# A change to a kernel

A Trainium2 kernel in Tile. Each change is traced through the code before it is run; then its result is given, and at the end why.

## The inputs

From the reference program:

~~~python
D_MODEL = 1024
BATCH = 1
SEQ = 1024
DEPTH = 1
D_MIX = D_MODEL
SB_HEADS = 8
SB_HEAD_DIM = 64
D_SB = SB_HEADS * SB_HEAD_DIM
D_RG = D_MIX - D_SB
RG_BLOCKS = 8
RG_BLOCK_DIM = D_RG // RG_BLOCKS
CONV_WIDTH = 4
RG_C = 8.0
D_IN_PROJ = 3 * D_SB + 2 * D_RG
Q_BLOCK = 128
PEER_HEADS = 8
PEER_N_KEYS = 128
PEER_N_EXPERTS = PEER_N_KEYS * PEER_N_KEYS
PEER_D_KEY = 256
PEER_HALF = PEER_D_KEY // 2
PEER_TOPK = 16
TOKEN_CHUNK = 128
EPS = 1e-6
kernel_name = "hymba_stickbreak_rglru_peer"
_drawn_inputs = setup_inputs
def setup_inputs(seed: int = 0) -> dict:
    key = jax.random.key(seed)
    ks = jax.random.split(key, 24)
    f32 = jnp.float32
    def nrm(k, shape, scale):
        return jax.random.normal(k, shape, f32) * scale
    def gain(k, shape):
        return 1.0 + 0.02 * jax.random.normal(k, shape, f32)
    u_a = jax.random.uniform(ks[11], (DEPTH, D_RG), f32, 0.9, 0.999)
    a_base = u_a ** (1.0 / RG_C)
    rg_lambda = jnp.log(a_base) - jnp.log1p(-a_base)
    return {
        "x": jax.random.normal(ks[0], (BATCH, SEQ, D_MODEL), f32),
        "norm_mix": gain(ks[1], (DEPTH, D_MODEL)),
        "w_in": nrm(ks[2], (DEPTH, D_MODEL, D_IN_PROJ), D_MODEL ** -0.5),
        "q_norm": gain(ks[3], (DEPTH, SB_HEAD_DIM)),
        "k_norm": gain(ks[4], (DEPTH, SB_HEAD_DIM)),
        "conv_w": nrm(ks[5], (DEPTH, CONV_WIDTH, D_RG), CONV_WIDTH ** -0.5),
        "conv_b": nrm(ks[6], (DEPTH, D_RG), 0.01),
        "rg_w_a": nrm(ks[7], (DEPTH, RG_BLOCKS, RG_BLOCK_DIM, RG_BLOCK_DIM), RG_BLOCK_DIM ** -0.5),
        "rg_b_a": nrm(ks[8], (DEPTH, D_RG), 0.01),
        "rg_w_x": nrm(ks[9], (DEPTH, RG_BLOCKS, RG_BLOCK_DIM, RG_BLOCK_DIM), RG_BLOCK_DIM ** -0.5),
        "rg_b_x": nrm(ks[10], (DEPTH, D_RG), 0.01),
        "rg_lambda": rg_lambda,
        "out_norm_sb": gain(ks[12], (DEPTH, D_SB)),
        "out_norm_rg": gain(ks[13], (DEPTH, D_RG)),
        "w_out": nrm(ks[14], (DEPTH, D_MIX, D_MODEL), D_MIX ** -0.5),
        "norm_ffn": gain(ks[15], (DEPTH, D_MODEL)),
        "peer_w_query": nrm(ks[16], (DEPTH, D_MODEL, PEER_HEADS, PEER_D_KEY), D_MODEL ** -0.5),
        "peer_sub_keys": nrm(ks[17], (DEPTH, PEER_HEADS, 2, PEER_N_KEYS, PEER_HALF), PEER_HALF ** -0.5),
        "peer_u": nrm(ks[18], (DEPTH, PEER_N_EXPERTS, D_MODEL), D_MODEL ** -0.5),
        "peer_v": nrm(ks[19], (DEPTH, PEER_N_EXPERTS, D_MODEL), PEER_HEADS ** -0.5),
    }
def setup_inputs(seed=0):
    import zlib
    import numpy as np
    out = dict(_drawn_inputs(seed))
    spreads = {}
    factors = {'q_norm': 4.887,
     'k_norm': 5.635,
     'rg_b_a': 24.264,
     'rg_b_x': 8.0,
     'out_norm_sb': 10.563,
     'out_norm_rg': 10.247,
     'norm_ffn': 10.064}
    for name, (base, spread) in spreads.items():
        noise = np.random.default_rng([zlib.crc32(name.encode()), seed]).standard_normal(out[name].shape)
        drawn = base * np.exp(spread * noise) if base else spread * noise
        out[name] = __import__('jax').numpy.asarray(drawn.astype(out[name].dtype))
    for name, factor in factors.items():
        out[name] = (out[name] * factor).astype(out[name].dtype)
    return out
~~~

## The kernel

This version passes the check below.

~~~python
from contextlib import ExitStack
import concourse.bass as bass
import concourse.tile as tile
from concourse import mybir
from concourse._compat import with_exitstack
F32 = mybir.dt.float32
F32R = mybir.dt.float32r
BF16 = mybir.dt.bfloat16
I32 = mybir.dt.int32
U32 = mybir.dt.uint32
AF = mybir.ActivationFunctionType
OP = mybir.AluOpType
AX = mybir.AxisListType
PSUM = bass.MemoryType.PSUM
P = 128
S = 1024
D = 1024
DK = D // P
H = 8
HD = 64
EPS = 1e-6
NEG = -3.0e38
TOPK = 16
NSLOT = 128
NT = S // P
NA = 6
NBUF = 6
NDT = 4
TB = 32
GE = 4
V_GMIX, V_QG, V_KG, V_CW, V_CB, V_BA, V_BX, V_LAM = 0, 8, 9, 10, 26, 30, 34, 38
N_VEC = 42
@with_exitstack
def layer(ctx, tc, x, w_in, w_out, w_q, vecs, rows, rga, rgx, skT, eu, ev, euT, out,
          groups=((0, 1, 2, 3), (4, 5, 6, 7)), dbg=None):
    nc = tc.nc
    dbg = dbg or {}
    cp = ctx.enter_context(tc.tile_pool(name="consts", bufs=1, side="left"))
    gat = ctx.enter_context(tc.tile_pool(name="gat", bufs=1, side="left"))
    actp = ctx.enter_context(tc.tile_pool(name="actp", bufs=1, side="left"))
    wp = ExitStack()
    pp = ExitStack()
    wk = wp.enter_context(tc.tile_pool(name="wk", bufs=1, side="right"))
    sp_ = ExitStack()
    keep = sp_.enter_context(tc.tile_pool(name="keep", bufs=1, side="right"))
    vec = cp.tile([P, N_VEC], F32, name="vec")
    nc.sync.dma_start(vec, vecs)
    sb_row = cp.tile([P, 512], F32, name="sb_row")
    nc.sync.dma_start(sb_row, rows[0:1, D:D + 512].to_broadcast([P, 512]))
    rg_g = cp.tile([P, 4], F32, name="rg_g")
    nc.sync.dma_start(rg_g, rows[0, D + 512:D + 1024].rearrange("(k p) -> p k", p=P))
    wab = []
    for nm, src in (("wa", rga), ("wx", rgx)):
        w = cp.tile([P, 4, P], F32, name=nm)
        nc.vector.memset(w, 0.0)
        for s in range(2):
            nc.sync.dma_start(w[s * 64:(s + 1) * 64, :, s * 64:(s + 1) * 64], src[s * 64:(s + 1) * 64])
        wab.append(w)
    ji = cp.tile([P, P], I32, name="ji")
    nc.gpsimd.iota(ji, pattern=[[1, P]], base=0, channel_multiplier=-1)
    ident = cp.tile([P, P], F32, name="ident")
    nc.vector.tensor_scalar(ident, ji, 0.0, None, op0=OP.is_equal)
    ident_b = cp.tile([P, P], BF16, name="ident_b")
    nc.vector.tensor_scalar(ident_b, ji, 0.0, None, op0=OP.is_equal)
    cmask = cp.tile([P, P], BF16, name="cmask")
    nc.vector.tensor_scalar(cmask, ji, 0.0, -1.0e30, op0=OP.is_ge, op1=OP.mult)
    ones = cp.tile([P, P], F32, name="ones")
    nc.vector.memset(ones, 1.0)
    zero = cp.tile([P, 1], F32, name="zero")
    nc.vector.memset(zero, 0.0)
    eps = cp.tile([P, 1], F32, name="eps")
    nc.vector.memset(eps, EPS)
    i16 = cp.tile([P, 16], BF16, name="i16")
    ii16 = cp.tile([P, 16], I32, name="ii16")
    nc.gpsimd.iota(ii16, pattern=[[1, 16]], base=0, channel_multiplier=0)
    nc.vector.tensor_copy(i16, ii16)
    iof = cp.tile([P, P], F32, name="iof")
    ioi = cp.tile([P, P], I32, name="ioi")
    nc.gpsimd.iota(ioi, pattern=[[1, P]], base=0, channel_multiplier=0)
    nc.vector.tensor_copy(iof, ioi)
    qkg = cp.tile([P, 2], F32, name="qkg")
    nc.vector.tensor_scalar(qkg[:, 0:1], vec[:, V_QG:V_QG + 1], 0.125, None, op0=OP.mult)
    nc.vector.tensor_copy(qkg[:, 1:2], vec[:, V_KG:V_KG + 1])
    lam = vec[:, V_LAM:V_LAM + 4]
    sp = cp.tile([P, 4, 4], F32, name="sp")
    nc.scalar.activation(sp[:, 0], lam, AF.Abs)
    nc.scalar.activation(sp[:, 1], sp[:, 0], AF.Exp, scale=-1.0)
    nc.scalar.activation(sp[:, 2], sp[:, 1], AF.Ln, bias=ones[:, 0:1])
    nc.vector.tensor_scalar(sp[:, 3], lam, -1.0, 0.0, op0=OP.mult, op1=OP.max)
    cs = cp.tile([P, 2, 4], F32, name="cs")
    nc.vector.tensor_tensor(cs[:, 1], sp[:, 2], sp[:, 3], op=OP.add)
    nc.vector.tensor_scalar(cs[:, 0], cs[:, 1], -8.0, None, op0=OP.mult)
    nc.vector.tensor_scalar(cs[:, 1], cs[:, 1], 8.0, None, op0=OP.mult)
    kT = keep.tile([P, 4, S], F32, name="kT")
    vt = keep.tile([P, NT, 512], F32, name="vt")
    xr_tail = keep.tile([P, 4, 3], F32, name="xr_tail")
    nc.vector.memset(xr_tail, 0.0)
    hs_tail = keep.tile([P, 4, 1], F32, name="hs_tail")
    nc.vector.memset(hs_tail, 0.0)
    ps = pp.enter_context(tc.tile_pool(name="ps", bufs=1, space=PSUM))
    gw = sp_.enter_context(tc.tile_pool(name="gw", bufs=1, side="right"))
    stream = sp_.enter_context(tc.tile_pool(name="stream", bufs=1, side="right"))
    dr = ctx.enter_context(tc.tile_pool(name="dr", bufs=1, space=bass.MemoryType.DRAM))
    x1d = [dr.tile([P, D], F32, name=f"x1d{i}") for i in range(NT)]
    h2d = [dr.tile([P, D], F32, name=f"h2d{i}") for i in range(NT)]
    def bank(name, tag="mm", bufs=4):
        return ps.tile([P, 512], F32, tag=tag, name=name, bufs=bufs)
    def big(name, cols=D, dtype=F32):
        return wk.tile([P, cols], dtype, tag="A", name=name, bufs=NA)
    def half(name, cols=512):
        return wk.tile([P, cols], F32, tag="B", name=name, bufs=NBUF)
    def split(hi, lo, src):
        nc.scalar.activation(hi, src, AF.Copy)
        nc.vector.tensor_tensor(lo, src, hi.bitcast(F32), op=OP.subtract)
    def stream_w(w, c0, nc_, k0, nk, name):
        raw = stream.tile([P, nk, nc_], F32, tag="wraw", name=name + "r", bufs=2)
        nc.sync.dma_start(raw, w[k0 * P:(k0 + nk) * P, c0:c0 + nc_].rearrange("(k p) n -> p k n", p=P))
        hi = stream.tile([P, nk, nc_], F32R, tag="whi", name=name + "h", bufs=2)
        lo = stream.tile([P, nk, nc_], F32R, tag="wlo", name=name + "l", bufs=2)
        split(hi, lo, raw)
        return hi, lo
    def rstd_of(ss, n):
        nc.scalar.activation(ss, ss, AF.Sqrt, scale=1.0 / n, bias=eps[:ss.shape[0], 0:1])
        nc.vector.reciprocal(ss, ss)
    def mm3(dst, a, b, first=True, last=True):
        n = len(a)
        i = 0
        for u, v in ((1, 0), (0, 1), (0, 0)):
            for k in range(n):
                nc.tensor.matmul(dst, a[k][u], b[k][v], start=first and i == 0, stop=last and i == 3 * n - 1)
                i += 1
    def tokens_mm(act, tiles_n, w, c0, name):
        acc = [bank(name) for _ in range(tiles_n)]
        for q in range(2):
            wh, wl = stream_w(w, c0, 256, 4 * q, 4, name)
            wr = [(wh[:, k, :], wl[:, k, :]) for k in range(4)]
            for i in range(tiles_n):
                al = [(act[0][:, 4 * q + k, i * P:(i + 1) * P], act[1][:, 4 * q + k, i * P:(i + 1) * P]) for k in range(4)]
                mm3(acc[i][:, :256], al, wr, first=q == 0, last=q == 1)
        return acc
    def chans_mm(act, T, w, c0, name):
        wh, wl = stream_w(w, c0, P, 0, DK, name)
        dst = bank(name)
        mm3(dst[:, :T], [(wh[:, k, :], wl[:, k, :]) for k in range(DK)],
            [(act[0][:, k, :], act[1][:, k, :]) for k in range(DK)])
        return dst
    def norm_T(xt, row, act, t, k0, nk, h):
        n = nk * P
        ss = wk.tile([P, 1], F32, tag="ss", name="ss", bufs=6)
        sq = big("sq")
        nc.scalar.activation(sq[:, :n], xt, AF.Square, accum_out=ss)
        rstd_of(ss, n)
        nc.vector.scalar_tensor_tensor(h, xt, ss, row, op0=OP.mult, op1=OP.mult)
        for c in range(nk // 4):
            pt = ps.tile([P, 4, P], F32, tag="tp", name="pt", bufs=2)
            for k in range(4):
                nc.tensor.transpose(pt[:, k, :], h[:, (4 * c + k) * P:(4 * c + k + 1) * P], ident)
            d = slice(k0 + 4 * c, k0 + 4 * c + 4)
            split(act[0][:, d, t * P:(t + 1) * P], act[1][:, d, t * P:(t + 1) * P], pt)
    topk_out = {}
    def group(g, tiles):
        n = len(tiles)
        T = n * P
        t0 = tiles[0] * P
        act = [actp.tile([P, DK, T], F32R, tag=f"act{i}", name=f"act{i}") for i in range(2)]
        org = gw.tile([P, 4, T], F32, name="org")
        qT = gw.tile([P, 4, T], F32, name="qT")
        mix_row = big("mix_row")
        nc.sync.dma_start(mix_row, rows[0:1, 2 * D:3 * D].to_broadcast([P, D]))
        for i, tl in enumerate(tiles):
            xt = big("xt")
            nc.sync.dma_start(xt, x[tl * P:(tl + 1) * P, :])
            norm_T(xt, mix_row, act, i, 0, 8, big("hrow"))
        for c in (2, 3, 0, 1, 4, 5):
            isv, isk, cc = c >= 4, c // 2 == 1, c % 2
            acc = tokens_mm(act, n, w_in, c * 256, "pq")
            if isv:
                for i, tl in enumerate(tiles):
                    nc.scalar.activation(vt[:, tl, cc * 256:(cc + 1) * 256], acc[i][:, :256], AF.Copy)
                continue
            st = wk.tile([P, n * 4], F32, tag="qkst", name="qkst", bufs=2)
            raw = big("qkraw").rearrange("p (a c) -> p a c", c=256)
            for i in range(n):
                sq = half("qksq")
                nc.scalar.activation(sq[:, :256], acc[i][:, :256], AF.Square)
                nc.scalar.activation(raw[:, i, :], acc[i][:, :256], AF.Copy)
                nc.vector.tensor_reduce(st[:, 4 * i:4 * i + 4], sq[:, :256].rearrange("p (h d) -> p h d", d=HD), axis=AX.X, op=OP.add)
            rstd_of(st, HD)
            rv = raw[:, :n, :].rearrange("p a (h d) -> p (a h) d", d=HD)
            nc.vector.tensor_tensor(rv, rv, st[:, :, None].to_broadcast([P, n * 4, HD]), op=OP.mult)
            dst, off = (kT, t0) if isk else (qT, 0)
            for i in range(n):
                pt = ps.tile([P, 4, P], F32, tag="tp", name="pt", bufs=2)
                for k in range(2):
                    nc.tensor.transpose(pt[:, k, :], raw[:, i, k * P:(k + 1) * P], ident)
                nc.scalar.activation(dst[:, 2 * cc:2 * cc + 2, off + i * P:off + (i + 1) * P], pt[:, 0:2, :], AF.Copy,
                                     scale=qkg[:, int(isk):int(isk) + 1])
        for e in range(4):
            px = chans_mm(act, T, w_in, 1536 + e * P, "px")
            xrg = wk.tile([P, 3 + T], F32, tag="xrg", name="xrg", bufs=2)
            nc.vector.tensor_copy(xrg[:, 0:3], xr_tail[:, e, :])
            nc.scalar.activation(xrg[:, 3:], px[:, :T], AF.Copy)
            nc.vector.tensor_copy(xr_tail[:, e, :], xrg[:, T:T + 3])
            pg = chans_mm(act, T, w_in, 2048 + e * P, "pg")
            gg = half("gg")
            nc.scalar.activation(gg[:, :T], pg[:, :T], AF.Gelu_apprx_tanh)
            xc = half("xc")[:, :T]
            nc.vector.tensor_scalar(xc, xrg[:, 0:T], vec[:, V_CW + 4 * e:V_CW + 4 * e + 1], vec[:, V_CB + e:V_CB + e + 1],
                                    op0=OP.mult, op1=OP.add)
            for j in range(1, 4):
                nc.vector.scalar_tensor_tensor(xc, xrg[:, j:j + T], vec[:, V_CW + 4 * e + j:V_CW + 4 * e + j + 1], xc,
                                               op0=OP.mult, op1=OP.add)
            gates = []
            for wgt, vb, nm in ((wab[0], V_BA, "r"), (wab[1], V_BX, "i")):
                pa = bank("pa")
                nc.tensor.matmul(pa[:, :T], wgt[:, e, :], xc, start=True, stop=True)
                gt = half("gate" + nm)[:, :T]
                nc.scalar.activation(gt, pa[:, :T], AF.Sigmoid, bias=vec[:, vb + e:vb + e + 1])
                gates.append(gt)
            r, ig = gates
            th = half("th")[:, :T]
            nc.scalar.activation(th, r, AF.Tanh, scale=cs[:, 1, e:e + 1])
            a = half("a")[:, :T]
            nc.scalar.activation(a, r, AF.Exp, scale=cs[:, 0, e:e + 1])
            nc.scalar.activation(r, a, AF.Square)
            nc.vector.scalar_tensor_tensor(th, r, 1.0, th, op0=OP.add, op1=OP.mult)
            nc.scalar.activation(th, th, AF.Sqrt)
            nc.vector.tensor_tensor(ig, ig, xc, op=OP.mult)
            nc.vector.tensor_tensor(ig, ig, th, op=OP.mult)
            nc.vector.tensor_tensor_scan(xc, a, ig, hs_tail[:, e, :], op0=OP.mult, op1=OP.add)
            nc.vector.tensor_copy(hs_tail[:, e, :], xc[:, T - 1:T])
            nc.vector.tensor_tensor(org[:, e, :], xc, gg[:, :T], op=OP.mult)
        for i, tl in enumerate(tiles):
            N = (tl + 1) * P
            osb = half("osb")
            for h in range(H):
                pr, pp = h // 2, slice((h % 2) * HD, (h % 2) * HD + HD)
                be, om, pc = big("be"), big("om"), big("pc")
                for c0 in range(0, N, 512):
                    w = min(512, N - c0)
                    z = bank("z")
                    diag = c0 + w == N
                    nc.tensor.matmul(z[:, :w], qT[pp, pr, i * P:(i + 1) * P], kT[pp, pr, c0:c0 + w], start=True, stop=not diag)
                    if diag:
                        nc.tensor.matmul(z[:, w - P:w], ident_b, cmask, start=False, stop=True)
                    nc.scalar.activation(be[:, c0:c0 + w], z[:, :w], AF.Sigmoid)
                    nc.scalar.activation(om[:, c0:c0 + w], z[:, :w], AF.Sigmoid, scale=-1.0)
                nc.vector.memset(pc[:, N - 1:N], 1.0)
                nc.vector.tensor_tensor_scan(pc[:, N - 2::-1], om[:, N - 1:0:-1], zero.to_broadcast([P, N - 1]), 1.0,
                                             op0=OP.mult, op1=OP.add)
                nc.vector.tensor_tensor(be[:, :N], be[:, :N], pc[:, :N], op=OP.mult)
                wT = big("wT").rearrange("p (j q) -> p j q", q=P)
                for j0 in range(0, tl + 1, 4):
                    m = min(4, tl + 1 - j0)
                    pt = ps.tile([P, 4, P], F32, tag="tp", name="pt", bufs=2)
                    for j in range(m):
                        nc.tensor.transpose(pt[:, j, :], be[:, (j0 + j) * P:(j0 + j + 1) * P], ident)
                    nc.scalar.activation(wT[:, j0:j0 + m, :], pt[:, :m, :], AF.Copy)
                po = bank("po", "po", 2)
                for j in range(tl + 1):
                    nc.tensor.matmul(po[:, :HD], wT[:, j, :], vt[:, j, h * HD:(h + 1) * HD], start=j == 0, stop=j == tl)
                nc.scalar.activation(osb[:, h * HD:(h + 1) * HD], po[:, :HD], AF.Copy)
            norm_T(osb, sb_row, act, i, 0, 4, osb)
        pn = bank("pn")
        for e in range(4):
            sq = half("rsq")[:, :T]
            nc.scalar.activation(sq, org[:, e, :], AF.Square)
            nc.tensor.matmul(pn[:, :T], ones, sq, start=e == 0, stop=e == 3)
        rr = half("rr")[:, :T]
        nc.scalar.activation(rr, pn[:, :T], AF.Sqrt, scale=1.0 / 512, bias=eps[:, 0:1])
        nc.vector.reciprocal(rr, rr)
        for e in range(4):
            nc.vector.scalar_tensor_tensor(org[:, e, :], org[:, e, :], rg_g[:, e:e + 1], rr, op0=OP.mult, op1=OP.mult)
            split(act[0][:, 4 + e, :], act[1][:, 4 + e, :], org[:, e, :])
        x1 = []
        for i, tl in enumerate(tiles):
            t = big("x1")
            nc.sync.dma_start(t, x[tl * P:(tl + 1) * P, :])
            x1.append(t)
        for c in range(4):
            acc = tokens_mm(act, n, w_out, c * 256, "pm")
            for i in range(n):
                d = x1[i][:, c * 256:(c + 1) * 256]
                nc.vector.tensor_tensor(d, acc[i][:, :256], d, op=OP.add)
        ffn_row = big("ffn_row")
        nc.sync.dma_start(ffn_row, rows[0:1, 0:D].to_broadcast([P, D]))
        for i, tl in enumerate(tiles):
            nc.sync.dma_start(x1d[tl], x1[i])
            h2 = big("h2")
            norm_T(x1[i], ffn_row, act, i, 0, 8, h2)
            nc.sync.dma_start(h2d[tl], h2)
        tv = [wk.tile([P, 16, 16], F32, tag="tv", name="tv", bufs=n) for _ in range(n)]
        ti = [wk.tile([P, 16, 16], U32, tag="ti", name="ti", bufs=n) for _ in range(n)]
        for hp in range(16):
            pq = chans_mm(act, T, w_q, hp * P, "pqq")
            qq = half("qq")
            nc.scalar.activation(qq[:, :T], pq[:, :T], AF.Copy)
            skh = wk.tile([P, P], F32, tag="skh", name="skh", bufs=2)
            nc.sync.dma_start(skh, skT[:, hp, :])
            sc = bank("sc")
            for i in range(n):
                nc.tensor.matmul(sc[:, i * P:(i + 1) * P], qq[:, i * P:(i + 1) * P], skh, start=True, stop=True)
            ssb = half("ssb")
            nc.scalar.activation(ssb[:, :T], sc[:, :T], AF.Copy)
            for i in range(n):
                sx = ssb[:, i * P:(i + 1) * P]
                for r in range(2):
                    v8 = tv[i][:, hp, 8 * r:8 * r + 8]
                    nc.vector.max(v8, sx)
                    nc.vector.max_index(ti[i][:, hp, 8 * r:8 * r + 8], v8, sx)
                    if r == 0:
                        nc.vector.match_replace(sx, v8, sx, NEG)
        for i, tl in enumerate(tiles):
            ca = big("cand")[:, :640].rearrange("p (h a b) -> p h a b", h=8, a=10)
            nc.vector.memset(ca, NEG)
            s1, s2 = tv[i][:, 0::2, :], tv[i][:, 1::2, :]
            def outer(dst, a0, na, nb):
                sh = [P, 8, na, nb]
                if na == 1:
                    nc.vector.tensor_tensor(dst, s1[:, :, a0:a0 + 1].to_broadcast([P, 8, nb]), s2[:, :, 0:nb], op=OP.add)
                elif nb == 1:
                    nc.vector.tensor_tensor(dst, s1[:, :, a0:a0 + na], s2[:, :, 0:1].to_broadcast([P, 8, na]), op=OP.add)
                else:
                    nc.vector.tensor_tensor(dst, s1[:, :, a0:a0 + na, None].to_broadcast(sh), s2[:, :, None, 0:nb].to_broadcast(sh), op=OP.add)
            outer(ca[:, :, 0:2, :].rearrange("p h a b -> p h (a b)"), 0, 1, 16)
            outer(ca[:, :, 2, :], 1, 1, 8)
            outer(ca[:, :, 3, 0:5], 2, 1, 5)
            outer(ca[:, :, 4, 0:4], 3, 1, 4)
            outer(ca[:, :, 5, 0:3], 4, 1, 3)
            outer(ca[:, :, 6:9, 0:2], 5, 3, 2)
            outer(ca[:, :, 9, :], 8, 8, 1)
            bv = wk.tile([P, 8, 16], F32, tag="bv", name="bv", bufs=2)
            bi = wk.tile([P, 8, 16], U32, tag="bi", name="bi", bufs=2)
            for h in range(8):
                cx = ca[:, h].rearrange("p a b -> p (a b)")
                for r in range(2):
                    v8 = bv[:, h, 8 * r:8 * r + 8]
                    nc.vector.max(v8, cx)
                    nc.vector.max_index(bi[:, h, 8 * r:8 * r + 8], v8, cx)
                    if r == 0:
                        nc.vector.match_replace(cx, v8, cx, NEG)
            ri = wk.tile([P, 2, 8, 16], I32, tag="ri", name="ri", bufs=1)
            bii = bi.bitcast(I32)
            nc.vector.tensor_scalar(ri[:, 0], bii, 3, None, op0=OP.logical_shift_right)
            nc.vector.tensor_scalar(ri[:, 1], bii, 7, None, op0=OP.bitwise_and)
            fr = big("fr").rearrange("p (s h k) -> p s h k", s=8, h=8)
            nc.vector.tensor_scalar(fr[:, 0], ri[:, 0], -1.0, 0.0, op0=OP.add, op1=OP.max)
            nc.vector.scalar_tensor_tensor(fr[:, 1], ri[:, 0], 9.0, ri[:, 1], op0=OP.is_equal, op1=OP.mult)
            nc.vector.tensor_scalar(fr[:, 2], ri[:, 0], 1.0, 8.0, op0=OP.is_equal, op1=OP.mult)
            nc.vector.tensor_tensor(fr[:, 3], ri[:, 1], fr[:, 1], op=OP.subtract)
            ab = wk.tile([P, 2, 8, 16], BF16, tag="ab", name="ab", bufs=1)
            nc.vector.tensor_tensor(ab[:, 0], fr[:, 0], fr[:, 1], op=OP.add)
            nc.vector.tensor_tensor(ab[:, 1], fr[:, 2], fr[:, 3], op=OP.add)
            tb = wk.tile([P, 8, 2, 16], BF16, tag="tb", name="tb", bufs=1)
            nc.vector.tensor_copy(tb, ti[i].rearrange("p (h s) k -> p h s k", s=2))
            ij = gat.tile([P, 2, 8, 16], F32, tag="ij", name="ij", bufs=n)
            for s in range(2):
                oh = big("oh", 2048, BF16).rearrange("p (h a b) -> p h a b", h=8, a=16)
                sh = [P, 8, 16, 16]
                nc.vector.tensor_tensor(oh.rearrange("p h a b -> p (h a) b"), ab[:, s].rearrange("p h k -> p (h k)")[:, :, None].to_broadcast([P, 128, 16]),
                                        i16[:, None, :].to_broadcast([P, 128, 16]), op=OP.is_equal)
                nc.vector.tensor_tensor(oh, oh, tb[:, :, s, None, :].to_broadcast(sh), op=OP.mult)
                nc.vector.tensor_reduce(ij[:, s].rearrange("p h k -> p (h k)"), oh.rearrange("p h a b -> p (h a) b"), axis=AX.X, op=OP.add)
            idx = gat.tile([P, NSLOT], I32, tag="idx", name="idx", bufs=NT)
            nc.vector.scalar_tensor_tensor(idx, ij[:, 0].rearrange("p h k -> p (h k)"), 128.0, ij[:, 1].rearrange("p h k -> p (h k)"),
                                           op0=OP.mult, op1=OP.add)
            gtl = gat.tile([P, 8, 16], F32, tag="g", name="g", bufs=NT)
            nc.vector.tensor_tensor(gtl, bv, bv[:, :, 0:1].to_broadcast([P, 8, 16]), op=OP.subtract)
            nc.scalar.activation(gtl, gtl, AF.Exp)
            gs = wk.tile([P, 8], F32, tag="gs", name="gs", bufs=2)
            nc.vector.tensor_reduce(gs, gtl, axis=AX.X, op=OP.add)
            nc.vector.reciprocal(gs, gs)
            nc.vector.tensor_tensor(gtl, gtl, gs[:, :, None].to_broadcast([P, 8, 16]), op=OP.mult)
            topk_out[tl] = (idx, gtl, ij)
            if "x1" in dbg:
                nc.sync.dma_start(dbg["x1"][tl * P:(tl + 1) * P, :], x1[i])
                nc.sync.dma_start(dbg["idx"][tl * P:(tl + 1) * P, :], idx)
                nc.sync.dma_start(dbg["g"][tl * P:(tl + 1) * P, :], gtl.rearrange("p h k -> p (h k)"))
        return act
    NB = 16
    def gather_tile(tl, pools):
        idx, gtl, _ = topk_out[tl]
        gf = gtl.rearrange("p h k -> p (h k)")
        y = pools[-1].tile([P, D], F32, tag="y", name="y", bufs=1)
        nc.sync.dma_start(y, x1d[tl])
        h2 = pools[-1].tile([P, D], F32, tag="h2", name="h2", bufs=1)
        nc.sync.dma_start(h2, h2d[tl])
        for b in range(NSLOT // NB):
            sl = slice(b * NB, (b + 1) * NB)
            dots = gat.tile([P, NB], F32, tag="dots", name="dots", bufs=3)
            for s in range(b * NB, (b + 1) * NB):
                u = pools[s % len(pools)].tile([P, D], F32, tag="u", name="u", bufs=2)
                nc.gpsimd.indirect_dma_start(out=u, out_offset=None, in_=eu, in_offset=bass.IndirectOffsetOnAxis(ap=idx[:, s:s + 1], axis=0))
                nc.vector.scalar_tensor_tensor(u, u, 1.0, h2, op0=OP.mult, op1=OP.mult, accum_out=dots[:, s - b * NB:s - b * NB + 1])
            nc.scalar.activation(dots, dots, AF.Gelu_apprx_tanh)
            nc.vector.tensor_tensor(dots, dots, gf[:, sl], op=OP.mult)
            for s in range(b * NB, (b + 1) * NB):
                v = pools[s % len(pools)].tile([P, D], F32, tag="v", name="v", bufs=2)
                nc.gpsimd.indirect_dma_start(out=v, out_offset=None, in_=ev, in_offset=bass.IndirectOffsetOnAxis(ap=idx[:, s:s + 1], axis=0))
                nc.vector.scalar_tensor_tensor(y, v, dots[:, s - b * NB:s - b * NB + 1], y, op0=OP.mult, op1=OP.add)
        nc.sync.dma_start(out[tl * P:(tl + 1) * P, :], y)
    dense = groups[-1]
    ND = len(dense) * P
    NBLK = ND // TB
    gd = [dr.tile([P, P, TB], F32, name=f"gd{b}") for b in range(NBLK)]
    def gates(i, tl, gp):
        idx, gtl, ij = topk_out[tl]
        tr = gp.tile([P, 3, P], F32, tag="tr", name="tr", bufs=2)
        pt = ps.tile([P, 4, P], F32, tag="tp", name="pt", bufs=2)
        for k, src in enumerate((ij[:, 0], ij[:, 1], gtl)):
            nc.tensor.transpose(pt[:, k, :], src.rearrange("p h k -> p (h k)"), ident)
        nc.scalar.activation(tr, pt[:, 0:3, :], AF.Copy)
        for b in range(P // TB):
            gs = gp.tile([P, P, TB], F32, tag="gs", name="gs", bufs=2)
            for t4 in range(0, TB, 4):
                pg = bank("pgt")
                for t in range(4):
                    tk = b * TB + t4 + t
                    oa = gp.tile([P, P], F32, tag="oa", name="oa", bufs=4)
                    ob = gp.tile([P, P], F32, tag="ob", name="ob", bufs=4)
                    nc.vector.tensor_scalar(oa, iof, tr[:, 0, tk:tk + 1], tr[:, 2, tk:tk + 1], op0=OP.is_equal, op1=OP.mult)
                    nc.vector.tensor_scalar(ob, iof, tr[:, 1, tk:tk + 1], None, op0=OP.is_equal)
                    nc.tensor.matmul(pg[:, t * P:(t + 1) * P], ob, oa, start=True, stop=True)
                nc.scalar.activation(gs[:, :, t4:t4 + 4].rearrange("p i t -> p t i"), pg.rearrange("p (t i) -> p t i", t=4), AF.Copy)
            nc.sync.dma_start(gd[i * (P // TB) + b], gs)
    def dense_experts(act):
        dp = ctx.enter_context(tc.tile_pool(name="dp", bufs=1, side="right"))
        pd = ctx.enter_context(tc.tile_pool(name="pd", bufs=1, space=PSUM))
        hk = [(act[0][:, k, :], act[1][:, k, :]) for k in range(DK)]
        nt = len(dense)
        quads = [(t, d) for d in range(2) for t in range(nt)]
        held, rot = quads[:6], quads[6:]
        acc = {q: pd.tile([P, 512], F32, name=f"acc{q[0]}_{q[1]}") for q in held}
        yr = {q: dp.tile([P, 512], F32, name=f"yr{q[0]}_{q[1]}") for q in rot}
        wts, vs = {}, {}
        def vprod(dst, e, q, first, last):
            t, d = q
            wl = tuple(x[:, t * P:(t + 1) * P] for x in wts[e])
            mm3(dst, [wl], [vs[e][d]], first=first, last=last)
        for e in range(P):
            if e % GE == 0:
                gt = dp.tile([P, NBLK, GE, TB], F32, tag="gt", name="gt", bufs=2)
                for b in range(NBLK):
                    nc.sync.dma_start(gt[:, b], gd[b][:, e:e + GE, :])
            ur = dp.tile([P, DK, P], F32, tag="raw", name="ur", bufs=3)
            nc.sync.dma_start(ur, euT[e])
            uh = dp.tile([P, DK, P], F32R, tag="uh", name="uh", bufs=2)
            ul = dp.tile([P, DK, P], F32R, tag="ul", name="ul", bufs=2)
            split(uh, ul, ur)
            vr = dp.tile([P, D], F32, tag="raw", name="vr", bufs=3)
            nc.sync.dma_start(vr, ev[e * P:(e + 1) * P, :])
            vs[e] = []
            for d in range(2):
                vh = dp.tile([P, 512], F32R, tag=f"vh{d}", name="vh", bufs=(2, GE + 1)[d])
                vl = dp.tile([P, 512], F32R, tag=f"vl{d}", name="vl", bufs=(2, GE + 1)[d])
                split(vh, vl, vr[:, d * 512:(d + 1) * 512])
                vs[e].append((vh, vl))
            sp = pd.tile([P, 512], F32, tag="s", name="s")
            mm3(sp[:, :ND], [(uh[:, k, :], ul[:, k, :]) for k in range(DK)], hk)
            ga = dp.tile([P, ND], F32, tag="ga", name="ga", bufs=2)
            nc.scalar.activation(ga, sp[:, :ND], AF.Gelu_apprx_tanh)
            nc.vector.tensor_tensor(ga.rearrange("p (b t) -> p b t", t=TB), ga.rearrange("p (b t) -> p b t", t=TB), gt[:, :, e % GE, :], op=OP.mult)
            wh = dp.tile([P, ND], F32R, tag="wh", name="wh", bufs=GE + 1)
            wl = dp.tile([P, ND], F32R, tag="wl", name="wl", bufs=GE + 1)
            split(wh, wl, ga)
            wts[e] = (wh, wl)
            for q in held:
                vprod(acc[q], e, q, e == 0, e == P - 1)
            if e % GE == GE - 1:
                for q in rot:
                    pr = pd.tile([P, 512], F32, tag="rot", name="rot")
                    for f in range(e - GE + 1, e + 1):
                        vprod(pr, f, q, f == e - GE + 1, f == e)
                    if e == GE - 1:
                        nc.vector.tensor_copy(yr[q], pr)
                    else:
                        nc.vector.tensor_tensor(yr[q], yr[q], pr, op=OP.add)
        for t, d in quads:
            xo = dp.tile([P, 512], F32, tag="ga", name="xo", bufs=2)
            tl = dense[t]
            nc.sync.dma_start(xo, x1d[tl][:, d * 512:(d + 1) * 512])
            nc.vector.tensor_tensor(xo, xo, acc[t, d] if (t, d) in acc else yr[t, d], op=OP.add)
            nc.sync.dma_start(out[tl * P:(tl + 1) * P, d * 512:(d + 1) * 512], xo)
    for g, tiles in enumerate(groups):
        act = group(g, tiles)
    if dbg:
        sp_.close()
        wp.close()
        pp.close()
        return
    sp_.close()
    gp = wp.enter_context(tc.tile_pool(name="gp", bufs=1, side="right"))
    for i, tl in enumerate(dense):
        gates(i, tl, gp)
    wp.close()
    pp.close()
    gat2 = ctx.enter_context(tc.tile_pool(name="gat2", bufs=1, side="right"))
    dense_experts(act)
    for tiles in groups[:-1]:
        for tl in tiles:
            gather_tile(tl, [gat] if tl == 0 else [gat, gat2])
_OUTS = [((1, 1024, 1024), 'float32')]
def layouts(inputs):
    import numpy as np
    a = {k: np.asarray(v) for k, v in inputs.items()}
    def ch(v):
        return np.reshape(v, (-1, P)).T
    cw = a["conv_w"][0].reshape(4, 4, P).transpose(2, 1, 0).reshape(P, 16)
    vecs = np.concatenate([
        ch(a["norm_mix"][0]), np.tile(a["q_norm"][0], 2)[:, None], np.tile(a["k_norm"][0], 2)[:, None], cw,
        ch(a["conv_b"][0]), ch(a["rg_b_a"][0]), ch(a["rg_b_x"][0]), ch(a["rg_lambda"][0])], axis=1)
    rows = np.concatenate([a["norm_ffn"][0], a["out_norm_sb"][0], a["out_norm_rg"][0], a["norm_mix"][0]])[None]
    def blocks(w):
        return w.reshape(4, 2, 64, 64).transpose(1, 2, 0, 3).reshape(P, 4, 64)
    return {
        "x": a["x"][0], "w_in": a["w_in"][0], "w_out": a["w_out"][0], "w_q": a["peer_w_query"][0].reshape(D, 2048),
        "vecs": vecs, "rows": rows, "rga": blocks(a["rg_w_a"][0]), "rgx": blocks(a["rg_w_x"][0]),
        "skT": a["peer_sub_keys"][0].reshape(16, P, P).transpose(2, 0, 1),
        "eu": a["peer_u"][0], "ev": a["peer_v"][0],
        "euT": a["peer_u"][0].reshape(P, P, DK, P).transpose(0, 3, 2, 1),
    }
def kernel(**inputs):
    import numpy as np
    import concourse.bacc as _bacc
    from concourse.bass_utils import run_bass_kernel_spmd as _run
    nc = _bacc.Bacc("TRN2", target_bir_lowering=False, num_devices=1)
    arrays, args = {}, {}
    for name, v in layouts(inputs).items():
        v = np.ascontiguousarray(v)
        arrays[f"in_{name}_dram"] = v
        args[name] = nc.dram_tensor(f"in_{name}_dram", v.shape, mybir.dt.from_np(v.dtype), kind="ExternalInput").ap()
    o = nc.dram_tensor("out_0_dram", (S, D), F32, kind="ExternalOutput").ap()
    with tile.TileContext(nc) as tc:
        layer(tc, **args, out=o)
    r = _run(nc, [arrays], core_ids=[0])
    return r.results[0]["out_0_dram"].reshape(_OUTS[0][0])
~~~

## The check

Each version is built for the chip and then run in the instruction-level simulator with its race detector on. The run must end, and the outputs must be finite and agree with the reference within bounds. A version can fail by a data race, a semaphore race, a deadlock, NaN or inf, wrong values, a read of memory that it has not written, or a refusal by the build. The simulator fills memory that was never written with NaN and refuses most reads of bytes that still belong to an earlier tile. Tile gives a tile its slot at its first write; tiles of one tag take their slots in the order in which the code first writes them, while other ready work may be reordered; a deadlock over slots is found when the kernel is built.

## Change 1, to the kernel above

~~~diff
--- before.py
+++ after.py
@@ -8,6 +8,7 @@
 BF16 = mybir.dt.bfloat16
 I32 = mybir.dt.int32
 U32 = mybir.dt.uint32
+U16 = mybir.dt.uint16
 AF = mybir.ActivationFunctionType
 OP = mybir.AluOpType
 AX = mybir.AxisListType
@@ -24,7 +25,8 @@
 NSLOT = 128
 NT = S // P
 NA = 6
-NBUF = 6
+NBUF = 5
+UV = 6
 NDT = 4
 TB = 32
 GE = 4
@@ -32,7 +34,7 @@
 N_VEC = 42
 @with_exitstack
 def layer(ctx, tc, x, w_in, w_out, w_q, vecs, rows, rga, rgx, skT, eu, ev, euT, out,
-          groups=((0, 1, 2, 3), (4, 5, 6, 7)), dbg=None):
+          groups=((0,), (1, 2, 3), (4, 5, 6, 7)), dbg=None):
     nc = tc.nc
     dbg = dbg or {}
     cp = ctx.enter_context(tc.tile_pool(name="consts", bufs=1, side="left"))
@@ -78,6 +80,8 @@
     ioi = cp.tile([P, P], I32, name="ioi")
     nc.gpsimd.iota(ioi, pattern=[[1, P]], base=0, channel_multiplier=0)
     nc.vector.tensor_copy(iof, ioi)
+    nof = cp.tile([P, P], F32, name="nof")
+    nc.vector.tensor_scalar(nof, iof, -1.0, None, op0=OP.mult)
     qkg = cp.tile([P, 2], F32, name="qkg")
     nc.vector.tensor_scalar(qkg[:, 0:1], vec[:, V_QG:V_QG + 1], 0.125, None, op0=OP.mult)
     nc.vector.tensor_copy(qkg[:, 1:2], vec[:, V_KG:V_KG + 1])
@@ -112,9 +116,11 @@
     def split(hi, lo, src):
         nc.scalar.activation(hi, src, AF.Copy)
         nc.vector.tensor_tensor(lo, src, hi.bitcast(F32), op=OP.subtract)
-    def stream_w(w, c0, nc_, k0, nk, name):
+    def stream_w(w, c0, nc_, k0, nk, exact, name):
         raw = stream.tile([P, nk, nc_], F32, tag="wraw", name=name + "r", bufs=2)
         nc.sync.dma_start(raw, w[k0 * P:(k0 + nk) * P, c0:c0 + nc_].rearrange("(k p) n -> p k n", p=P))
+        if exact:
+            return (raw,)
         hi = stream.tile([P, nk, nc_], F32R, tag="whi", name=name + "h", bufs=2)
         lo = stream.tile([P, nk, nc_], F32R, tag="wlo", name=name + "l", bufs=2)
         split(hi, lo, raw)
@@ -122,28 +128,35 @@
     def rstd_of(ss, n):
         nc.scalar.activation(ss, ss, AF.Sqrt, scale=1.0 / n, bias=eps[:ss.shape[0], 0:1])
         nc.vector.reciprocal(ss, ss)
-    def mm3(dst, a, b, first=True, last=True):
+    def mm(dst, a, b, first=True, last=True):
         n = len(a)
+        terms = ((0, 0),) if len(a[0]) == 1 else ((1, 0), (0, 1), (0, 0))
         i = 0
-        for u, v in ((1, 0), (0, 1), (0, 0)):
+        for u, v in terms:
             for k in range(n):
-                nc.tensor.matmul(dst, a[k][u], b[k][v], start=first and i == 0, stop=last and i == 3 * n - 1)
+                nc.tensor.matmul(dst, a[k][u], b[k][v], start=first and i == 0, stop=last and i == len(terms) * n - 1)
                 i += 1
+    def cut(parts, k, sl=slice(None)):
+        return tuple(x[:, k, sl] for x in parts)
     def tokens_mm(act, tiles_n, w, c0, name):
         acc = [bank(name) for _ in range(tiles_n)]
         for q in range(2):
-            wh, wl = stream_w(w, c0, 256, 4 * q, 4, name)
-            wr = [(wh[:, k, :], wl[:, k, :]) for k in range(4)]
+            wp = stream_w(w, c0, 256, 4 * q, 4, len(act) == 1, name)
             for i in range(tiles_n):
-                al = [(act[0][:, 4 * q + k, i * P:(i + 1) * P], act[1][:, 4 * q + k, i * P:(i + 1) * P]) for k in range(4)]
-                mm3(acc[i][:, :256], al, wr, first=q == 0, last=q == 1)
+                mm(acc[i][:, :256], [cut(act, 4 * q + k, slice(i * P, (i + 1) * P)) for k in range(4)],
+                   [cut(wp, k) for k in range(4)], first=q == 0, last=q == 1)
         return acc
     def chans_mm(act, T, w, c0, name):
-        wh, wl = stream_w(w, c0, P, 0, DK, name)
+        wp = stream_w(w, c0, P, 0, DK, len(act) == 1, name)
         dst = bank(name)
-        mm3(dst[:, :T], [(wh[:, k, :], wl[:, k, :]) for k in range(DK)],
-            [(act[0][:, k, :], act[1][:, k, :]) for k in range(DK)])
+        mm(dst[:, :T], [cut(wp, k) for k in range(DK)], [cut(act, k) for k in range(DK)])
         return dst
+    def put(act, k0, nk, t0, t1, src):
+        d = [x[:, k0:k0 + nk, t0:t1] for x in act]
+        if len(d) == 1:
+            nc.scalar.activation(d[0], src, AF.Copy)
+        else:
+            split(d[0], d[1], src)
     def norm_T(xt, row, act, t, k0, nk, h):
         n = nk * P
         ss = wk.tile([P, 1], F32, tag="ss", name="ss", bufs=6)
@@ -155,22 +168,26 @@
             pt = ps.tile([P, 4, P], F32, tag="tp", name="pt", bufs=2)
             for k in range(4):
                 nc.tensor.transpose(pt[:, k, :], h[:, (4 * c + k) * P:(4 * c + k + 1) * P], ident)
-            d = slice(k0 + 4 * c, k0 + 4 * c + 4)
-            split(act[0][:, d, t * P:(t + 1) * P], act[1][:, d, t * P:(t + 1) * P], pt)
-    topk_out = {}
+            put(act, k0 + 4 * c, 4, t * P, (t + 1) * P, pt)
+    topk_out, acts = {}, {}
     def group(g, tiles):
         n = len(tiles)
         T = n * P
         t0 = tiles[0] * P
-        act = [actp.tile([P, DK, T], F32R, tag=f"act{i}", name=f"act{i}") for i in range(2)]
-        org = gw.tile([P, 4, T], F32, name="org")
-        qT = gw.tile([P, 4, T], F32, name="qT")
+        if n == 1:
+            act = [actp.tile([P, DK, T], F32, tag="act0", name="act0")]
+        else:
+            act = [actp.tile([P, DK, T], F32R, tag=f"act{i}", name=f"act{i}") for i in range(2)]
+        acts[g] = act
+        org = gw.tile([P, 4, T], F32, tag="org", name="org")
+        qT = gw.tile([P, 4, T], F32, tag="qT", name="qT")
         mix_row = big("mix_row")
         nc.sync.dma_start(mix_row, rows[0:1, 2 * D:3 * D].to_broadcast([P, D]))
         for i, tl in enumerate(tiles):
             xt = big("xt")
             nc.sync.dma_start(xt, x[tl * P:(tl + 1) * P, :])
             norm_T(xt, mix_row, act, i, 0, 8, big("hrow"))
+        yield
         for c in (2, 3, 0, 1, 4, 5):
             isv, isk, cc = c >= 4, c // 2 == 1, c % 2
             acc = tokens_mm(act, n, w_in, c * 256, "pq")
@@ -197,7 +214,7 @@
                                      scale=qkg[:, int(isk):int(isk) + 1])
         for e in range(4):
             px = chans_mm(act, T, w_in, 1536 + e * P, "px")
-            xrg = wk.tile([P, 3 + T], F32, tag="xrg", name="xrg", bufs=2)
+            xrg = wk.tile([P, 3 + T], F32, tag="xrg", name="xrg", bufs=1)
             nc.vector.tensor_copy(xrg[:, 0:3], xr_tail[:, e, :])
             nc.scalar.activation(xrg[:, 3:], px[:, :T], AF.Copy)
             nc.vector.tensor_copy(xr_tail[:, e, :], xrg[:, T:T + 3])
@@ -235,7 +252,7 @@
             osb = half("osb")
             for h in range(H):
                 pr, pp = h // 2, slice((h % 2) * HD, (h % 2) * HD + HD)
-                be, om, pc = big("be"), big("om"), big("pc")
+                be, om = big("be"), big("om")
                 for c0 in range(0, N, 512):
                     w = min(512, N - c0)
                     z = bank("z")
@@ -245,10 +262,9 @@
                         nc.tensor.matmul(z[:, w - P:w], ident_b, cmask, start=False, stop=True)
                     nc.scalar.activation(be[:, c0:c0 + w], z[:, :w], AF.Sigmoid)
                     nc.scalar.activation(om[:, c0:c0 + w], z[:, :w], AF.Sigmoid, scale=-1.0)
-                nc.vector.memset(pc[:, N - 1:N], 1.0)
-                nc.vector.tensor_tensor_scan(pc[:, N - 2::-1], om[:, N - 1:0:-1], zero.to_broadcast([P, N - 1]), 1.0,
+                nc.vector.tensor_tensor_scan(om[:, N - 1:0:-1], om[:, N - 1:0:-1], zero.to_broadcast([P, N - 1]), 1.0,
                                              op0=OP.mult, op1=OP.add)
-                nc.vector.tensor_tensor(be[:, :N], be[:, :N], pc[:, :N], op=OP.mult)
+                nc.vector.tensor_tensor(be[:, :N - 1], be[:, :N - 1], om[:, 1:N], op=OP.mult)
                 wT = big("wT").rearrange("p (j q) -> p j q", q=P)
                 for j0 in range(0, tl + 1, 4):
                     m = min(4, tl + 1 - j0)
@@ -271,7 +287,7 @@
         nc.vector.reciprocal(rr, rr)
         for e in range(4):
             nc.vector.scalar_tensor_tensor(org[:, e, :], org[:, e, :], rg_g[:, e:e + 1], rr, op0=OP.mult, op1=OP.mult)
-            split(act[0][:, 4 + e, :], act[1][:, 4 + e, :], org[:, e, :])
+            put(act, 4 + e, 1, 0, T, org[:, e:e + 1, :])
         x1 = []
         for i, tl in enumerate(tiles):
             t = big("x1")
@@ -289,8 +305,8 @@
             h2 = big("h2")
             norm_T(x1[i], ffn_row, act, i, 0, 8, h2)
             nc.sync.dma_start(h2d[tl], h2)
-        tv = [wk.tile([P, 16, 16], F32, tag="tv", name="tv", bufs=n) for _ in range(n)]
-        ti = [wk.tile([P, 16, 16], U32, tag="ti", name="ti", bufs=n) for _ in range(n)]
+        tv = [wk.tile([P, 16, 16], F32, tag="tv", name="tv", bufs=4) for _ in range(n)]
+        ti = [wk.tile([P, 16, 16], U16, tag="ti", name="ti", bufs=4) for _ in range(n)]
         for hp in range(16):
             pq = chans_mm(act, T, w_q, hp * P, "pqq")
             qq = half("qq")
@@ -310,6 +326,7 @@
                     nc.vector.max_index(ti[i][:, hp, 8 * r:8 * r + 8], v8, sx)
                     if r == 0:
                         nc.vector.match_replace(sx, v8, sx, NEG)
+        yield
         for i, tl in enumerate(tiles):
             ca = big("cand")[:, :640].rearrange("p (h a b) -> p h a b", h=8, a=10)
             nc.vector.memset(ca, NEG)
@@ -353,7 +370,10 @@
             nc.vector.tensor_tensor(ab[:, 1], fr[:, 2], fr[:, 3], op=OP.add)
             tb = wk.tile([P, 8, 2, 16], BF16, tag="tb", name="tb", bufs=1)
             nc.vector.tensor_copy(tb, ti[i].rearrange("p (h s) k -> p h s k", s=2))
-            ij = gat.tile([P, 2, 8, 16], F32, tag="ij", name="ij", bufs=n)
+            if tl in groups[-1]:
+                ij = gat.tile([P, 2, 8, 16], F32, tag="ij", name="ij", bufs=NDT)
+            else:
+                ij = wk.tile([P, 2, 8, 16], F32, tag="ijw", name="ijw", bufs=1)
             for s in range(2):
                 oh = big("oh", 2048, BF16).rearrange("p (h a b) -> p h a b", h=8, a=16)
                 sh = [P, 8, 16, 16]
@@ -376,7 +396,6 @@
                 nc.sync.dma_start(dbg["x1"][tl * P:(tl + 1) * P, :], x1[i])
                 nc.sync.dma_start(dbg["idx"][tl * P:(tl + 1) * P, :], idx)
                 nc.sync.dma_start(dbg["g"][tl * P:(tl + 1) * P, :], gtl.rearrange("p h k -> p (h k)"))
-        return act
     NB = 16
     def gather_tile(tl, pools):
         idx, gtl, _ = topk_out[tl]
@@ -389,13 +408,13 @@
             sl = slice(b * NB, (b + 1) * NB)
             dots = gat.tile([P, NB], F32, tag="dots", name="dots", bufs=3)
             for s in range(b * NB, (b + 1) * NB):
-                u = pools[s % len(pools)].tile([P, D], F32, tag="u", name="u", bufs=2)
+                u = pools[s % len(pools)].tile([P, D], F32, tag="uv", name="u", bufs=UV if pools[s % len(pools)] is gat else 3)
                 nc.gpsimd.indirect_dma_start(out=u, out_offset=None, in_=eu, in_offset=bass.IndirectOffsetOnAxis(ap=idx[:, s:s + 1], axis=0))
                 nc.vector.scalar_tensor_tensor(u, u, 1.0, h2, op0=OP.mult, op1=OP.mult, accum_out=dots[:, s - b * NB:s - b * NB + 1])
             nc.scalar.activation(dots, dots, AF.Gelu_apprx_tanh)
             nc.vector.tensor_tensor(dots, dots, gf[:, sl], op=OP.mult)
             for s in range(b * NB, (b + 1) * NB):
-                v = pools[s % len(pools)].tile([P, D], F32, tag="v", name="v", bufs=2)
+                v = pools[s % len(pools)].tile([P, D], F32, tag="uv", name="v", bufs=UV if pools[s % len(pools)] is gat else 3)
                 nc.gpsimd.indirect_dma_start(out=v, out_offset=None, in_=ev, in_offset=bass.IndirectOffsetOnAxis(ap=idx[:, s:s + 1], axis=0))
                 nc.vector.scalar_tensor_tensor(y, v, dots[:, s - b * NB:s - b * NB + 1], y, op0=OP.mult, op1=OP.add)
         nc.sync.dma_start(out[tl * P:(tl + 1) * P, :], y)
@@ -419,7 +438,11 @@
                     oa = gp.tile([P, P], F32, tag="oa", name="oa", bufs=4)
                     ob = gp.tile([P, P], F32, tag="ob", name="ob", bufs=4)
                     nc.vector.tensor_scalar(oa, iof, tr[:, 0, tk:tk + 1], tr[:, 2, tk:tk + 1], op0=OP.is_equal, op1=OP.mult)
-                    nc.vector.tensor_scalar(ob, iof, tr[:, 1, tk:tk + 1], None, op0=OP.is_equal)
+                    if t % 2:
+                        nc.vector.tensor_scalar(ob, iof, tr[:, 1, tk:tk + 1], None, op0=OP.is_equal)
+                    else:
+                        nc.scalar.activation(ob, nof, AF.Abs, bias=tr[:, 1, tk:tk + 1])
+                        nc.scalar.activation(ob, ob, AF.Relu, bias=ones[:, 0:1], scale=-1.0)
                     nc.tensor.matmul(pg[:, t * P:(t + 1) * P], ob, oa, start=True, stop=True)
                 nc.scalar.activation(gs[:, :, t4:t4 + 4].rearrange("p i t -> p t i"), pg.rearrange("p (t i) -> p t i", t=4), AF.Copy)
             nc.sync.dma_start(gd[i * (P // TB) + b], gs)
@@ -436,7 +459,7 @@
         def vprod(dst, e, q, first, last):
             t, d = q
             wl = tuple(x[:, t * P:(t + 1) * P] for x in wts[e])
-            mm3(dst, [wl], [vs[e][d]], first=first, last=last)
+            mm(dst, [wl], [vs[e][d]], first=first, last=last)
         for e in range(P):
             if e % GE == 0:
                 gt = dp.tile([P, NBLK, GE, TB], F32, tag="gt", name="gt", bufs=2)
@@ -456,7 +479,7 @@
                 split(vh, vl, vr[:, d * 512:(d + 1) * 512])
                 vs[e].append((vh, vl))
             sp = pd.tile([P, 512], F32, tag="s", name="s")
-            mm3(sp[:, :ND], [(uh[:, k, :], ul[:, k, :]) for k in range(DK)], hk)
+            mm(sp[:, :ND], [(uh[:, k, :], ul[:, k, :]) for k in range(DK)], hk)
             ga = dp.tile([P, ND], F32, tag="ga", name="ga", bufs=2)
             nc.scalar.activation(ga, sp[:, :ND], AF.Gelu_apprx_tanh)
             nc.vector.tensor_tensor(ga.rearrange("p (b t) -> p b t", t=TB), ga.rearrange("p (b t) -> p b t", t=TB), gt[:, :, e % GE, :], op=OP.mult)
@@ -481,8 +504,15 @@
             nc.sync.dma_start(xo, x1d[tl][:, d * 512:(d + 1) * 512])
             nc.vector.tensor_tensor(xo, xo, acc[t, d] if (t, d) in acc else yr[t, d], op=OP.add)
             nc.sync.dma_start(out[tl * P:(tl + 1) * P, d * 512:(d + 1) * 512], xo)
+    late = None
     for g, tiles in enumerate(groups):
-        act = group(g, tiles)
+        stages = group(g, tiles)
+        next(stages)
+        if late:
+            next(late, None)
+        next(stages)
+        late = stages
+    next(late, None)
     if dbg:
         sp_.close()
         wp.close()
@@ -495,7 +525,7 @@
     wp.close()
     pp.close()
     gat2 = ctx.enter_context(tc.tile_pool(name="gat2", bufs=1, side="right"))
-    dense_experts(act)
+    dense_experts(acts[len(groups) - 1])
     for tiles in groups[:-1]:
         for tl in tiles:
             gather_tile(tl, [gat] if tl == 0 else [gat, gat2])
~~~

### Trace

1. Hunks in diff order.
- `U16` is added; `NBUF` goes 6 to 5 (tag "B"); `UV = 6` is new; `groups` becomes ((0,), (1,2,3), (4,5,6,7)).
- `nof`, a [128,128] fp32 constant.
- `stream_w` gains `exact`; `mm3` becomes `mm`; `cut` and `put` are added; a one-tile group keeps fp32 `act0` and skips the split.
- `group` becomes a generator with two yields; `org` and `qT` get explicit tags.
- `xrg` goes from 2 slots to 1.
- `pc` is dropped; the scan runs in place in `om`; the product covers N-1 columns.
- `tv`/`ti` have 4 slots; `ti` is U16.
- `ij` stays in `gat` for the last group and becomes `ijw` in `wk` for the others.
- `u` and `v` share tag "uv", with 6 slots in `gat` and 3 in `gat2`.
- Half of the `ob` tiles come from ScalarE Abs then Relu.
- The driver loop interleaves stages and passes `acts[len(groups) - 1]`.

2. Generator order. Group 0 runs to yield 1, then yield 2. Group 1 runs to yield 1, group 0's tail runs, then group 1 goes to yield 2. Group 2 does the same with group 1's tail, and the final `next(late, None)` finishes group 2. Every group's `topk_out` is filled before `gates` and `gather_tile`. `next(late, None)` absorbs StopIteration, and each bare `next(stages)` meets a yield. The control flow closes.

3. `act0` has one slot with T = 128, 384, 512. Group 1 writes it in stage 1, after group 0's last read (`chans_mm(act, T, w_q, ...)`) was traced in stage 2. The tail reads only `tv`, `ti` and tiles made there. The slot is sized to the largest tile under the tag. The `tv`/`ti` slots hold 1, then 3, then 4 tiles, and each earlier tail is traced before the next group's first write of them. No cycle arises here.

4. Exact path: is the pairing consistent? `len(act) == 1` makes `stream_w` return `(raw,)`, so `terms` is `((0, 0),)` and the stop count is 1·n - 1. For `tokens_mm`, start falls at q=0, i=0 and stop at q=1, i=3. Both operands are fp32. `put(act, 4 + e, 1, 0, T, org[:, e:e + 1, :])` has shape [128,1,T] on both sides. This is consistent.

5. In-place scan: out and in are both `om[:, N - 1:0:-1]`, each element read and written at one address. After it, `om[j]` is the product of om over j..N-1. `be[:, :N - 1]` times `om[:, 1:N]` gives be[j] times the product above j, the former `pc[j]`. Column N-1 formerly multiplied by 1.0 and is now left alone. For N=128 that is 127 elements. The values agree.

6. ScalarE one-hot: `nof` is -i; Abs(-i + bias) = |c - i|; Relu(1 - that) is 1 at equality and 0 for any other integer. `nof` is written by VectorE before it is read, and the bias is a [128,1] pointer operand. `ti` as U16 holds 0..127, exact in the bf16 `tb`. The Trainium skill does not say whether the index output may be 16-bit; nothing printed forbids it.

7. Space, since the sum is close to the limit. Left side: constants about 10120; `gat` = ij 4096 + idx 4096 + g 4096 + y 4096 + h2 4096 + dots 192 + uv 24576 = 45248; `actp` 32768. Total 88136.
Right side in the group phase: `wk` = A 24576, B 10240, ss and qkst 320, xrg 2080, tv 4096, ti 2048, skh/bv/bi/ri 4096, ab/tb 1024, gs 64, ijw 1024 = 49568; keep 32832; gw 16384; stream 24576. Total 123360.
The sum is 211496 bytes. The Trainium skill's SBUF page gives about 208 KiB usable, 212992 bytes, so about 1.5 KB remains. Six slots in "B" would have needed 213544.
Dense phase: `dp` is 16384 + 12288 + 16384 + 28672 + 4096 + 20480 + 4096 = 102400, `gat2` is 20480, and with the left side that is 211016. Both phases fit.

8. Tag "A", 6 slots. Attention holds `be`, `om`, `wT`. The x1 phase holds 4 `x1`, `ffn_row` and one of `sq`/`h2`; `sq` dies at its own write, before `h2` is written. Six suffice. The tail's `cand`, `fr`, `oh` come while no x1 or `mix_row` still has readers ahead. This closes.

9. Tag "uv" in `gat`: each `u` dies at its product and each `v` at its add into `y`, in the order of first writes. `dots` does not depend on a later slot. This closes too.

10. Tag "B", now 5 slots. Can the gate section still run? For one `e`, the first writes are:
- `gg = half("gg")`, written by the Gelu: slot 1.
- `xc = half("xc")[:, :T]`, written by the convolution's first `tensor_scalar`: slot 2.
- `half("gate" + nm)` for "r": slot 3.
- the same for "i": slot 4.
- `th = half("th")[:, :T]`, written by Tanh: slot 5.
- `a = half("a")[:, :T]`, written by `nc.scalar.activation(a, r, AF.Exp, ...)`: a sixth tile.

Which of the five can be released before that Exp?
- `gg` is read by `nc.vector.tensor_tensor(org[:, e, :], xc, gg[:, :T], op=OP.mult)`, the last line, whose `xc` comes from the scan over `a`.
- `xc` is read by `ig, ig, xc` and then rewritten by the scan from `a`.
- `r` is the Exp's own input, then rewritten by `activation(r, a, AF.Square)`.
- `ig` feeds the scan together with `a`.
- `th` is read by `scalar_tensor_tensor(th, r, 1.0, th, ...)`, after the Square of `a`.

None is free. Every release lies behind an instruction that depends on `a`, and `a` cannot be written without a slot.

11. Could reordering help? `a` needs `r`; the tiles of the tag are first written in code order, so gg, xc, r, ig and th all hold slots before `a`. The old six slots met this count exactly. No hunk touches these lines: offsets 197→214 and 235→252 are both 17, so nothing between them changed. T does not matter, since each tile takes a whole slot. The cycle stands at e = 0 of group 0 and on every later trip.

12. Weighing. Steps 2 to 6 and 8 to 9 close, and step 7 shows the pools fit, so a refusal for lack of space is not expected before scheduling. The slot cycle of step 10 is certain on every schedule and is met at the first gate block, while the kernel is built. The forecast is a deadlock over the slots of tag "B".

Verdict before the run: it deadlocks (chance of passing: 3 in 100).

### Result

The version deadlocked.

~~~text
DeadlockException: Deadlock detected!
Tile skh_848 (needed by I-849, InstDMACopy from kernel.py::315) is waiting for a slot of tag 'skh' (without tag= or offset=, a tile's tag is its name) of pool 'wk' (bufs=2); all of that tag's slots are held by skh_800, skh_824.
Tile xrg_444 (needed by I-445, InstTensorCopy from kernel.py::218) is waiting for a slot of tag 'xrg' (without tag= or offset=, a tile's tag is its name) of pool 'wk' (bufs=1); all of that tag's slots are held by xrg_391.
Tile a_370 (needed by I-371, InstActivation from kernel.py::241) is waiting for a slot of tag 'B' of pool 'wk' (bufs=5); all of that tag's slots are held by gatei_366, gater_362, gg_353, th_368, xc_355.
Tile pxr_486 (needed by I-487, InstDMACopy from kernel.py::121) is waiting for a slot of tag 'wraw' of pool 'stream' (bufs=2); all of that tag's slots are held by pgr_448, pxr_433.
If the tiles on a line above must be live at the same time, raise bufs= for their tag or give some of them another tag.
  line 563, in kernel: with tile.TileContext(nc) as tc:
~~~

## Trying a fix

Step 10 found this fault. The line of tile `a_370` (tag 'B', bufs=5) names its five holders: `gg_353`, `xc_355`, `gater_362`, `gatei_366` and `th_368`. `NBUF = 5` set it off; the skh, xrg and wraw lines likely queue behind it. Step 7 leaves no room for a sixth slot beside the present pools, so the fix takes out one live tile.

~~~diff
--- before.py
+++ after.py
@@ -238,12 +238,11 @@
             th = half("th")[:, :T]
             nc.scalar.activation(th, r, AF.Tanh, scale=cs[:, 1, e:e + 1])
-            a = half("a")[:, :T]
-            nc.scalar.activation(a, r, AF.Exp, scale=cs[:, 0, e:e + 1])
-            nc.scalar.activation(r, a, AF.Square)
-            nc.vector.scalar_tensor_tensor(th, r, 1.0, th, op0=OP.add, op1=OP.mult)
+            nc.scalar.activation(r, r, AF.Exp, scale=cs[:, 0, e:e + 1])
+            nc.vector.tensor_tensor(ig, ig, xc, op=OP.mult)
+            nc.scalar.activation(xc, r, AF.Square)
+            nc.vector.scalar_tensor_tensor(th, xc, 1.0, th, op0=OP.add, op1=OP.mult)
             nc.scalar.activation(th, th, AF.Sqrt)
-            nc.vector.tensor_tensor(ig, ig, xc, op=OP.mult)
             nc.vector.tensor_tensor(ig, ig, th, op=OP.mult)
-            nc.vector.tensor_tensor_scan(xc, a, ig, hs_tail[:, e, :], op0=OP.mult, op1=OP.add)
+            nc.vector.tensor_tensor_scan(xc, r, ig, hs_tail[:, e, :], op0=OP.mult, op1=OP.add)
             nc.vector.tensor_copy(hs_tail[:, e, :], xc[:, T - 1:T])
             nc.vector.tensor_tensor(org[:, e, :], xc, gg[:, :T], op=OP.mult)
~~~

The gate block now writes five tiles of tag "B": `gg`, `xc`, `r`, `ig`, `th`. Exp overwrites `r` after Tanh has read it, and the square goes into `xc` after both matmuls and the product with `ig` have read it; the scan reads `r` and `ig`. Values and pool sizes stay the same. What remains is risk the deadlock hid: the 16-bit index output and the in-place scan in `om`. Chance of passing: 85 in 100.

The patched version passed the check.

The run confirms that with five tiles the gate block can be scheduled, and that the in-place scan and the 16-bit indices pass in the simulator; the patched version was not run on a chip. It cures the fault and keeps `NBUF = 5`. It gives up an overlap: Square now waits for the product of `ig` and `xc`, and so for the "i" gate. The lack of room for a sixth slot was not tested.

## Why change 1 failed

A tile gets its slot at its first write, as the stated check says. That it keeps the slot until its last use is not stated there; the message agrees with it. A tag therefore needs as many slots as it has tiles live at once. Before the change `NBUF = 6` equalled that number in the gate block, with none to spare, and that alone protected these lines.

On a chip. The build stops while the instructions are being ordered, so no program exists and nothing reaches a chip.

The trace in hindsight. The forecast was right. Step 10 decided it, and step 11 rightly places the stop at the first trip.

Step 3 is false in "The tail reads only `tv`, `ti` and tiles made there": the tail also reads the constant `i16`. That is harmless, since `i16` is written during set-up.

Step 7 is false in "keep 32832": rounding each tile to 32 bytes, as the step does for "xrg 2080", `xr_tail` takes 64 and `hs_tail` 32, which gives 32864. By the same rounding the constants take 10240, not "about 10120", so the group phase sums to 211648 and the dense phase to 211136. The conclusion that both fit is unchanged, and the patched version, which leaves every pool size alone, was built and passed.

The same pass bears out steps 5 and 6 for the check: the in-place scan and the U16 index output gave values within bounds.

To carry over. When a change lowers the slot count of a tag, adds a tile to it or keeps one of its tiles live longer, go through the tag's first writes in code order. Wherever the tiles written earlier can still hold every slot, check that one of them can be released without the tile that waits for a slot.
